# A change to a kernel

A Trainium2 kernel in raw Bass. Each change is traced through the code before it is run; then its result is given, and at the end why.

## The inputs

From the reference program:

~~~python
D_MODEL = 2048
BATCH = 1
SEQ = 1024
DEPTH = 1
DEC_BATCH = 8
DEC_SEQ = 16
PAST_LEN = 512
CHUNK = 64
Q_BLOCK = 128
EPS = 1e-6
D_CONV = D_MODEL // 2
CONV_WIDTH = 3
D_ATTN = D_MODEL - D_CONV
N_HEADS = 8
HEAD_DIM = D_ATTN // (2 * N_HEADS)
V_DIM = 2 * HEAD_DIM
D_PROJ = 3 * D_CONV + 3 * D_ATTN
SPLITS = (D_CONV, 2 * D_CONV, 3 * D_CONV, 3 * D_CONV + D_ATTN, 3 * D_CONV + 2 * D_ATTN)
N_GROUPS = 4
EXPERTS_PER_GROUP = 8
N_EXPERTS = N_GROUPS * EXPERTS_PER_GROUP
TOP_K = 2
D_EXPERT = 512
kernel_name = "hymba_conv_diffattn_hiermoe_stream_step"
_drawn_inputs = setup_inputs
def setup_inputs(seed: int = 0) -> dict:
    key = jax.random.key(seed)
    ks = jax.random.split(key, 24)
    nrm = lambda k, s, sc: jax.random.normal(k, s, jnp.float32) * sc
    L = DEPTH
    return {
        "x_prompt": nrm(ks[0], (BATCH, SEQ, D_MODEL), 1.0),
        "x_sample": nrm(ks[1], (DEC_BATCH, DEC_SEQ, D_MODEL), 1.0),
        "cache_k": nrm(ks[2], (L, DEC_BATCH, PAST_LEN, N_HEADS, 2, HEAD_DIM), 1.0),
        "cache_v": nrm(ks[3], (L, DEC_BATCH, PAST_LEN, N_HEADS, V_DIM), 1.0),
        "state_conv": nrm(ks[4], (L, DEC_BATCH, CONV_WIDTH - 1, D_CONV), 1.0),
        "norm_mix": 1.0 + nrm(ks[5], (L, D_MODEL), 0.02),
        "w_in": nrm(ks[6], (L, D_MODEL, D_PROJ), D_MODEL ** -0.5),
        "conv_w": nrm(ks[7], (L, CONV_WIDTH, D_CONV), CONV_WIDTH ** -0.5),
        "lambda_q1": nrm(ks[8], (L, HEAD_DIM), 0.1),
        "lambda_k1": nrm(ks[9], (L, HEAD_DIM), 0.1),
        "lambda_q2": nrm(ks[10], (L, HEAD_DIM), 0.1),
        "lambda_k2": nrm(ks[11], (L, HEAD_DIM), 0.1),
        "head_norm": 1.0 + nrm(ks[12], (L, V_DIM), 0.02),
        "w_out": nrm(ks[13], (L, D_MODEL, D_MODEL), D_MODEL ** -0.5),
        "norm_ffn": 1.0 + nrm(ks[14], (L, D_MODEL), 0.02),
        "w_router_group": nrm(ks[15], (L, D_MODEL, N_GROUPS), D_MODEL ** -0.5),
        "b_router_group": nrm(ks[16], (L, N_GROUPS), 0.01),
        "w_router_expert": nrm(ks[17], (L, D_MODEL, N_EXPERTS), D_MODEL ** -0.5),
        "b_router_expert": nrm(ks[18], (L, N_EXPERTS), 0.01),
        "w_expert_in": nrm(ks[19], (L, N_EXPERTS, D_MODEL, 2 * D_EXPERT), D_MODEL ** -0.5),
        "w_expert_out": nrm(ks[20], (L, N_EXPERTS, D_EXPERT, D_MODEL), D_EXPERT ** -0.5),
        "norm_final": 1.0 + nrm(ks[21], (D_MODEL,), 0.02),
    }
def setup_inputs(seed=0):
    import zlib
    import numpy as np
    out = dict(_drawn_inputs(seed))
    spreads = {}
    factors = {'lambda_k1': 6.625,
     'lambda_q2': 6.894,
     'head_norm': 9.5,
     'b_router_group': 15.372,
     'b_router_expert': 14.56,
     'norm_final': 7.59,
     'norm_ffn': 3.838}
    for name, (base, spread) in spreads.items():
        noise = np.random.default_rng([zlib.crc32(name.encode()), seed]).standard_normal(out[name].shape)
        drawn = base * np.exp(spread * noise) if base else spread * noise
        out[name] = __import__('jax').numpy.asarray(drawn.astype(out[name].dtype))
    for name, factor in factors.items():
        out[name] = (out[name] * factor).astype(out[name].dtype)
    return out
~~~

## The kernel

This version passes the check below. Parts that the changes do not touch are left out, as marked.

~~~python
from contextlib import ExitStack
import numpy as np
import concourse.bass as bass
from concourse import mybir
F32 = mybir.dt.float32
F32R = mybir.dt.float32r
I32 = mybir.dt.int32
U32 = mybir.dt.uint32
ALU = mybir.AluOpType
ACT = mybir.ActivationFunctionType
AX = mybir.AxisListType
ds = bass.ds
P = 128
D = 2048
PROMPT = 1024
STREAMS = 8
NEW = 16
PAST = 512
TOK = PROMPT + STREAMS * NEW
NT = TOK // P
KT = D // P
HALF = KT // 2
NB = 3
BLK = TOK // NB
DC = D // 2
CH = DC // P
HEADS = 8
DH = 64
VD = 128
SCALE = DH ** -0.5
LAM_INIT = 0.8 - 0.6
EPS = 1e-6
MASKED = -1e30
GROUPS = 4
PER = 8
EXPERTS = GROUPS * PER
# ... lines 37 to 43 left out
class Ctx:
    def __init__(self, nc, io):
        self.nc, self.io, self.in_use = nc, io, []
        self.passed = nc.alloc_semaphore("passed")
    def sem(self, name):
        self.in_use.append(self.nc.alloc_semaphore(name))
        return self.in_use[-1]
# ... lines 51 to 54 left out
    def start_at_one(self, eng, *sems):
        for sem in sems:
            eng.sem_inc(sem, 1)
    def hold(self, eng):
        eng.sem_inc(self.passed, 1)
    def sems(self, name, n):
        return [self.sem(f"{name}{i}") for i in range(n)]
def phase_norm(c, hT_hi, hT_lo):
    nc, io, sem = c.nc, c.io, c.sem
    SL = 3
    with ExitStack() as mem:
        x = mem.enter_context(nc.sbuf_tensor("n_x", [P, SL, D], F32))
        g = mem.enter_context(nc.sbuf_tensor("n_g", [P, D], F32))
        ssq = mem.enter_context(nc.sbuf_tensor("n_ssq", [P, SL], F32))
        rstd = mem.enter_context(nc.sbuf_tensor("n_rstd", [P, SL], F32))
        small = mem.enter_context(nc.sbuf_tensor("n_small", [19, DC], F32))
        junk = mem.enter_context(nc.psum_tensor("n_junk", [P, D], F32))
        tp = mem.enter_context(nc.psum_tensor("n_tp", [P, 4, 512], F32))
        x_loaded = c.sems("n_x_loaded", SL)
        x_done = c.sems("n_x_done", SL)
        g_loaded, squared, ms_done = sem("n_g_loaded"), sem("n_squared"), sem("n_ms_done")
        small_loaded, small_turned, small_kept = sem("n_small_loaded"), sem("n_small_turned"), sem("n_small_kept")
        rstd_done, h_ready, turned = sem("n_rstd_done"), sem("n_h_ready"), sem("n_turned")
        hi_done, lo_done, ident0, ident_ready = sem("n_hi_done"), sem("n_lo_done"), sem("n_ident0"), sem("n_ident_ready")
        lam_loaded, lam_step = sem("n_lam_loaded"), sem("n_lam_step")
        lam_exp = sem("n_lam_exp")
        lamb = mem.enter_context(nc.sbuf_tensor("n_lamb", [P, 4, DH], F32))
        lw = mem.enter_context(nc.sbuf_tensor("n_lw", [P, 8], F32))
        with nc.Block() as block:
            @block.sync
            def _(sp):
                sp.dma_start(g[:], io.norm_mix.to_broadcast([P, D])).then_inc(g_loaded, 16)
                with sp.Fori(0, NT // SL) as i:
                    for s in range(SL):
                        sp.wait_ge(x_done[s], i + 1)
# ... lines 90 to 96 stand in the diff
                pool.wait_ge(ident0, 1)
                pool.affine_select(out=c.ident[:], in_=c.ident[:], compare_op=ALU.not_equal, fill=1.0, base=0,
                                   pattern=[[-1, P]], channel_multiplier=1).then_inc(ident_ready, 1)
                pool.memset(c.eps[:], EPS).then_inc(ident_ready, 1)
            @block.scalar
            def _(act):
                def root(s, t):
                    act.activation(junk[:], x[:, s, :], ACT.Square, accum_out=ssq[:, s:s + 1]).then_inc(squared, 1)
                    act.wait_ge(squared, t + 1)
                    act.activation(ssq[:, s:s + 1], ssq[:, s:s + 1], ACT.Sqrt, bias=c.eps[:], scale=1.0 / D).then_inc(ms_done, 1)
                act.wait_ge(ident_ready, 2)
                act.wait_ge(x_loaded[0], 16)
                root(0, 0)
                def keep_hi(t, n):
                    for q in range(4):
                        act.wait_ge(turned, 4 * n + q + 1)
                        act.activation(hT_hi[:, 4 * q:4 * q + 4, ds(t * P, P)],
                                       tp[:, q, :].rearrange("p (a b) -> p a b", a=4), ACT.Copy).then_inc(hi_done, 1)
                with act.Fori(0, NT // SL - 1) as i:
# ... lines 116 to 131 left out
            def _(dve):
                dve.wait_ge(g_loaded, 16)
                with dve.Fori(0, NT // SL) as i:
                    for s in range(SL):
                        t = i * SL + s
                        dve.wait_ge(ms_done, t + 1)
                        dve.reciprocal(rstd[:, s:s + 1], ssq[:, s:s + 1]).then_inc(rstd_done, 1)
                        dve.wait_ge(rstd_done, t + 1)
                        dve.scalar_tensor_tensor(x[:, s, :], x[:, s, :], rstd[:, s:s + 1], g[:], ALU.mult,
                                                 ALU.mult).then_inc(h_ready, 1)
                        for q in range(4):
                            dve.wait_ge(hi_done, 4 * t + q + 1)
                            dve.tensor_tensor(hT_lo[:, 4 * q:4 * q + 4, ds(t * P, P)],
                                              tp[:, q, :].rearrange("p (a b) -> p a b", a=4),
                                              hT_hi[:, 4 * q:4 * q + 4, ds(t * P, P)], ALU.subtract).then_inc(lo_done, 1)
                dve.wait_ge(small_turned, 1)
                dve.tensor_copy(c.taps[:], tp[:, 0, 0:CH * 19].rearrange("p (a b) -> p a b", a=CH)).then_inc(small_kept, 1)
                dve.wait_ge(lam_loaded, 32)
                lv = lamb[:].rearrange("p (m a) d -> p m a d", m=2)
                dve.tensor_tensor(lv[:, :, 0, :], lv[:, :, 0, :], lv[:, :, 1, :], ALU.mult).then_inc(lam_step, 1)
                dve.wait_ge(lam_step, 1)
# ... lines 153 to 162 stand in the diff
                pe.wait_ge(ident_ready, 1)
                with pe.Fori(0, NT // SL) as i:
                    for s in range(SL):
                        t = i * SL + s
                        pe.wait_ge(h_ready, t + 1)
                        for q in range(4):
                            pe.wait_ge(lo_done, 4 * t + 1)
                            for j in range(4):
                                k = 4 * q + j
                                mm = pe.transpose(tp[:, q, j * P:(j + 1) * P], x[:, s, k * P:(k + 1) * P], c.ident[:])
                            mm.then_inc(turned, 1)
                        pe.wait_ge(turned, 4 * t + 4)
                        pe.sem_inc(x_done[s], 1)
                pe.wait_ge(small_loaded, 16)
                pe.wait_ge(lo_done, 4 * NT + 1)
                for j in range(CH):
                    mm = pe.transpose(tp[:, 0, j * 19:(j + 1) * 19], small[:, j * P:(j + 1) * P], c.ident[0:19, 0:19])
                mm.then_inc(small_turned, 1)
def weight_chunks(c, tag, w_raw, w_hi, w_lo):
# ... lines 182 to 189 left out
    def split_chunk(pool, n):
        for half in range(2):
            part = slice(half * HALF, (half + 1) * HALF)
# ... lines 193 to 216 left out
def phase_project(c, hT_hi, hT_lo):
    nc, io, sem = c.nc, c.io, c.sem
    NCONV = 3 * CH
    with ExitStack() as mem:
        def sb(name, shape, dt=F32):
            return mem.enter_context(nc.sbuf_tensor(name, shape, dt))
# ... lines 223 to 235 left out
        zeroed, step = sem("p_zeroed"), sem("p_conv_step")
# ... lines 237 to 243 left out
        with nc.Block() as block:
            @block.sync
            def _(sp):
                with sp.Fori(0, CH) as t:
                    for r, kind in enumerate((2, 1, 0)):
                        load(sp, t * 3 + r, lambda half: w[half, :, :, ds(t * P + kind * DC, P)])
                with sp.Fori(0, 3 * CH) as t:
                    load(sp, t + NCONV, lambda half: w[half, :, :, ds(t * P + 3 * DC, P)])
            @block.gpsimd
            def _(pool):
                pool.memset(up[:, 0:2], 0.0).then_inc(zeroed, 1)
                with pool.Fori(0, N) as n:
                    split_chunk(pool, n)
            @block.tensor
            def _(pe):
# ... lines 259 to 365 left out
            def _(act):
# ... lines 367 to 381 left out
                act.wait_ge(rows_stored, 16 * 2 * CH + 1)
                act.wait_ge(e_stored, 16 * 3 * CH + 1)
def head_norm(c, dve, o, square, ssq, rstd, step, n, root_ready):
    dve.wait_ge(root_ready, n + 1)
    dve.reciprocal(rstd[:], ssq[:]).then_inc(step, 1)
    dve.wait_ge(step, 4 * n + 3)
    dve.tensor_tensor(o[:], o[:], rstd[:].unsqueeze(2).to_broadcast([P, HEADS, VD]), ALU.mult).then_inc(step, 1)
    dve.wait_ge(step, 4 * n + 4)
def norm_sums(c, dve, o, square, ssq, step, n):
    dve.tensor_tensor(square[:], o[:], o[:], ALU.mult).then_inc(step, 1)
    dve.wait_ge(step, 4 * n + 1)
    dve.tensor_reduce(ssq[:], square[:], AX.X, ALU.add).then_inc(step, 1)
def phase_attend(c, a_hi, a_lo, o_hi, o_lo):
    nc, io, sem = c.nc, c.io, c.sem
    QT = PROMPT // P
    with ExitStack() as mem:
        def sb(name, shape, dt=F32):
            return mem.enter_context(nc.sbuf_tensor(name, shape, dt))
# ... lines 400 to 434 stand in the diff
                    pool.wait_ge(split_lo, t + 1)
                    pool.dma_start(a_raw[:], io.chunks[ds(t, 1), :, :].rearrange("a p n -> (a p) n")).then_inc(raw_loaded, 16)
                    pool.wait_ge(raw_loaded, 16 * (t + 1))
                    hi = a_hi[:, ds(t, 1), :].rearrange("p a b -> p (a b)")
# ... lines 439 to 549 stand in the diff
    KEYS = PAST + NEW
    PT = PAST // P
    with ExitStack() as mem:
        def sb(name, shape, dt=F32):
            return mem.enter_context(nc.sbuf_tensor(name, shape, dt))
        k = sb("d_k", [P, PT, DC])
        v = sb("d_v", [P, PT, DC])
        vn = sb("d_vn", [NEW, DC])
        kT = sb("d_kT", [P, HEADS, KEYS])
        qs = sb("d_q", [P, HEADS, P])
        qx = sb("d_qx", [P, HG, P])
        pr = sb("d_pr", [P, KEYS])
        mixer, mixl = sb("d_mixer", [P, HG * NEW]), sb("d_mixl", [P, HG * NEW])
        at = sb("d_at", [P, PT + 1, HG * NEW])
        orow = sb("d_orow", [NEW, DC])
        mx, nb, l, rl = (sb(f"d_{n}", [P, 1]) for n in ("mx", "nb", "l", "rl"))
        ssq, rstd = sb("d_ssq", [P, HEADS]), sb("d_rstd", [P, HEADS])
        o = k[:, 0, :].rearrange("p (a b) -> p a b", a=HEADS)
        square = k[:, 1, :].rearrange("p (a b) -> p a b", a=HEADS)
        t_ps = mem.enter_context(nc.psum_tensor("d_t", [P, 2, 512], F32))
        s_ps = mem.enter_context(nc.psum_tensor("d_s", [P, 1024], F32))
        at_ps = mem.enter_context(nc.psum_tensor("d_at_ps", [P, 512], F32))
        o_ps = mem.enter_context(nc.psum_tensor("d_o_ps", [P, 512], F32))
# ... lines 573 to 575 left out
        scores_done, step, exp_done, mixl_ready = sem("d_scores_done"), sem("d_step"), sem("d_exp_done"), sem("d_mixl_ready")
        at_done, at_kept, o_done, o_kept, o_stored = sem("d_at_done"), sem("d_at_kept"), sem("d_o_done"), sem("d_o_kept"), sem("d_o_stored")
        bias_ready = sem("d_bias_ready")
        o_loaded, nstep, root_ready, normed = sem("d_o_loaded"), sem("d_nstep"), sem("d_root_ready"), sem("d_normed")
        o_turned, hi_kept, lo_kept = sem("d_o_turned"), sem("d_hi_kept"), sem("d_lo_kept")
        G = HEADS // HG
        with nc.Block() as block:
            @block.sync
            def _(sp):
# ... lines 585 to 597 left out
            def _(pool):
                pool.memset(qx[:], 0.0).then_inc(qx_zeroed, 1)
            @block.tensor
            def _(pe):
# ... lines 602 to 646 left out
            def _(dve):
# ... lines 648 to 656 left out
                def spread_queries(b, hg, n):
                    dve.wait_ge(scores_done, n + 1)
                    for j in range(HG):
                        for m in range(2):
                            part = slice(m * DH, (m + 1) * DH)
# ... lines 662 to 664 left out
                with dve.Fori(0, STREAMS) as b:
                    spread_queries(b, 0, b * G)
                    for h in range(1, HEADS, 2):
                        dve.wait_ge(k_turned, b * HEADS + h + 2)
                        if h == 1:
                            dve.wait_ge(scores_done, b * G + 1)
                        dve.tensor_copy(kT[:, h, 0:PAST], t_ps[:, 1, :]).then_inc(kT_ready[1], 1)
                    for hg in range(G):
                        n = b * G + hg
                        dve.wait_ge(scores_done, n + 2)
                        dve.tensor_reduce(mx[:], s_ps[:, 0:KEYS], AX.X, ALU.max).then_inc(step, 1)
                        dve.wait_ge(step, 2 * n + 1)
                        dve.tensor_scalar(nb[:], mx[:], -SCALE, None, ALU.mult).then_inc(bias_ready, 1)
                        if hg == 0:
                            spread_queries(b, 1, n + 1)
                        dve.wait_ge(exp_done, n + 2)
                        dve.reciprocal(rl[:], l[:]).then_inc(step, 1)
                        dve.wait_ge(step, 2 * n + 2)
                        dve.tensor_scalar(mixl[:], mixer[:], rl[:], None, ALU.mult).then_inc(mixl_ready, 1)
                        dve.wait_ge(at_done, n + 2)
                        w = PT * HG * NEW
                        dve.tensor_copy(at[:, 0:PT, :].rearrange("p a b -> p (a b)"), at_ps[:, 0:w])
                        dve.tensor_copy(at[0:NEW, PT, :], at_ps[0:NEW, w:w + HG * NEW]).then_inc(at_kept, 1)
# ... lines 688 to 694 stand in the diff
                dve.wait_ge(lo_kept, 1)
            @block.scalar
            def _(act):
                with act.Fori(0, STREAMS) as b:
                    for h in range(0, HEADS, 2):
                        act.wait_ge(k_turned, b * HEADS + h + 2)
                        if h == 0:
                            act.wait_ge(scores_done, b * G + 1)
                        act.activation(kT[:, h, 0:PAST], t_ps[:, 0, :], ACT.Copy).then_inc(kT_ready[0], 1)
                    for hg in range(G):
                        n = b * G + hg
                        act.wait_ge(bias_ready, n + 1)
                        act.wait_ge(at_done, n + 1)
                        act.activation(pr[:], s_ps[:, 0:KEYS], ACT.Exp, bias=nb[:], scale=SCALE, accum_out=l[:]).then_inc(exp_done, 1)
# ... lines 709 to 711 left out
                        act.activation(orow[:, hg * 512:(hg + 1) * 512], o_ps[0:NEW, :], ACT.Copy).then_inc(o_kept, 1)
# ... lines 713 to 718 left out
def phase_mix_out(c, a_hi, a_lo, o_hi, o_lo):
    nc, io, sem = c.nc, c.io, c.sem
    with ExitStack() as mem:
        def sb(name, shape, dt=F32):
            return mem.enter_context(nc.sbuf_tensor(name, shape, dt))
# ... lines 724 to 737 left out
        with nc.Block() as block:
            @block.sync
            def _(sp):
                with sp.Fori(0, KT) as n:
                    load(sp, n, lambda half: w[half, :, :, ds(n * P, P)])
            @block.gpsimd
            def _(pool):
                with pool.Fori(0, KT) as n:
                    split_chunk(pool, n)
            @block.tensor
            def _(pe):
# ... lines 749 to 765 left out
            def _(dve):
# ... lines 767 to 772 left out
                def add_rows(m):
                    dve.wait_ge(x_loaded, 16 * (m + 1))
                    dve.wait_ge(rows_stored, 16 * m + 1)
                    for b in range(NB):
                        dve.wait_ge(e_turned, NB * m + b + 1)
                        add = dve.tensor_tensor(rows[:, b * NB:(b + 1) * NB, :],
# ... lines 779 to 787 left out
            def _(act):
                with act.Fori(0, KT) as n:
                    act.wait_ge(rows_ready, n + 1)
                    act.dma_start(x[:], x_cols[:, :, ds(n * P, P)]).then_inc(x_loaded, 16)
                    act.wait_ge(rows_ready, n + 2)
                    act.dma_start(x1_cols[:, :, ds(n * P, P)], rows[:]).then_inc(rows_stored, 16)
                act.wait_ge(rows_stored, 16 * KT + 1)
def phase_route(c):
    nc, io, sem = c.nc, c.io, c.sem
    SL = 3
    NP = TOPK * NT
    with ExitStack() as mem:
        def sb(name, shape, dt=F32):
            return mem.enter_context(nc.sbuf_tensor(name, shape, dt))
# ... lines 802 to 806 left out
        ssq, rstd = sb("r_ssq", [P, SL]), sb("r_rstd", [P, SL])
# ... lines 808 to 825 left out
        cum_ps = mem.enter_context(nc.psum_tensor("r_cum", [P, 2, 512], F32))
        x_loaded, x_turned, h_stored = c.sems("r_x_loaded", SL), c.sems("r_x_turned", SL), c.sems("r_h_stored", SL)
        params, squared, root_done, rstd_done = sem("r_params"), sem("r_squared"), sem("r_root_done"), sem("r_rstd_done")
        h_ready, turned, kept_a, kept_v = sem("r_h_ready"), sem("r_turned"), sem("r_kept_a"), sem("r_kept_v")
        logits_done, logits_kept = sem("r_logits_done"), sem("r_logits_kept")
        consts, step, gaps_ready, exps_done = sem("r_consts"), sem("r_step"), sem("r_gaps_ready"), sem("r_exps_done")
# ... lines 832 to 835 left out
            def _(sp):
                sp.dma_start(g[:], io.norm_ffn.to_broadcast([P, D])).then_inc(params, 16)
                sp.dma_start(wr[:], io.w_router.rearrange("(k p) n -> p k n", p=P)).then_inc(params, 16)
                sp.dma_start(br[:], io.b_router.to_broadcast([P, NR])).then_inc(params, 16)
                with sp.Fori(0, NT // SL) as i:
                    for s in range(SL):
                        sp.wait_ge(x_turned[s], i + 1)
                        c.hold(sp)
                        sp.wait_ge(h_stored[s], 16 * i + 1)
                        c.hold(sp)
                        sp.dma_start(x[:, s, :], io.x1[ds((i * SL + s) * P, P), :]).then_inc(x_loaded[s], 16)
# ... lines 847 to 871 left out
                def root(s, t):
                    act.activation(junk[:], x[:, s, :], ACT.Square, accum_out=ssq[:, s:s + 1]).then_inc(squared, 1)
                    act.wait_ge(squared, t + 1)
                    act.activation(ssq[:, s:s + 1], ssq[:, s:s + 1], ACT.Sqrt, bias=c.eps[:], scale=1.0 / D).then_inc(root_done, 1)
# ... lines 876 to 999 left out
def phase_experts(c):
    nc, io, sem = c.nc, c.io, c.sem
# ... lines 1002 to 1005 left out
    with ExitStack() as mem:
        def sb(name, shape, dt=F32):
            return mem.enter_context(nc.sbuf_tensor(name, shape, dt))
# ... lines 1009 to 1020 left out
        t_ps = mem.enter_context(nc.psum_tensor("e_t", [P, 2, 512], F32))
# ... lines 1022 to 1026 left out
        x_loaded, turned, t_hi, t_kept = sem("e_x_loaded"), sem("e_turned"), sem("e_t_hi"), c.sems("e_t_kept", 2)
# ... lines 1028 to 1038 left out
        with nc.Block() as block:
# ... lines 1040 to 1053 left out
                def body(t):
                    ex = sp.value_load(c.tile_expert[0:1, ds(t, 1)], min_val=0, max_val=EXPERTS - 1)
                    for u in range(AHEAD, UN):
                        load(t, ex, u)
                    nx = sp.value_load(c.tile_expert[0:1, ds(t + 1, 1)], min_val=0, max_val=EXPERTS - 1)
                    for u in range(AHEAD):
                        load(t + 1, nx, u)
                tiles(sp, body)
            @block.gpsimd
            def _(pool):
                def gather(t):
                    pool.wait_ge(idx_ready, t + 1)
                    c.hold(pool)
                    pool.indirect_dma_start(out=x[:], out_offset=None, in_=io.h2, in_offset=bass.IndirectOffsetOnAxis(
                        ap=gather_idx[:].bitcast(U32), axis=0)).then_inc(x_loaded, 16)
                gather(0)
                def body(t):
                    pool.wait_ge(turned, 5 * t + 4)
                    gather(t + 1)
                    pool.wait_ge(row_idx_ready, t + 1)
                    pool.wait_ge(y_kept_a, 2 * t + 2 + 1)
                    pool.wait_ge(y_kept_v, 2 * t + 2 + 1)
                    c.hold(pool)
                    pool.indirect_dma_start(out=io.expert_rows, out_offset=bass.IndirectOffsetOnAxis(ap=row_idx[:].bitcast(U32), axis=0),
                                            in_=y[:], in_offset=None, bounds_check=TOPK * TOK - 1, oob_is_err=False).then_inc(y_stored, 16)
                    pool.wait_ge(y_stored, 16 * t + 16)
                    pool.sem_inc(y_free, 1)
                count = tiles(pool, body)
                pool.wait_ge(y_stored, count * 16)
                pool.wait_ge(x_loaded, count * 16 + 16)
# ... lines 1084 to 1170 left out
            def _(dve):
# ... lines 1172 to 1187 left out
                def body(t):
# ... lines 1189 to 1209 left out
def phase_final(c):
    nc, io, sem = c.nc, c.io, c.sem
    SL = 3
    with ExitStack() as mem:
        def sb(name, shape, dt=F32):
            return mem.enter_context(nc.sbuf_tensor(name, shape, dt))
        x, r0, r1 = (sb(f"f_{n}", [P, SL, D]) for n in ("x", "r0", "r1"))
        g, junk = sb("f_g", [P, D]), sb("f_junk", [P, D])
        ssq, rstd = sb("f_ssq", [P, SL]), sb("f_rstd", [P, SL])
        loaded, stored = c.sems("f_loaded", SL), c.sems("f_stored", SL)
        g_loaded, step, summed = sem("f_g_loaded"), sem("f_step"), sem("f_summed")
        squared, root_done, rstd_done, ready = sem("f_squared"), sem("f_root_done"), sem("f_rstd_done"), sem("f_ready")
        with nc.Block() as block:
            @block.sync
            def _(sp):
                sp.dma_start(g[:], io.norm_final.to_broadcast([P, D])).then_inc(g_loaded, 16)
                with sp.Fori(0, NT // SL) as i:
                    for s in range(SL):
                        t = i * SL + s
                        sp.wait_ge(stored[s], 16 * i + 1)
                        sp.dma_start(x[:, s, :], io.x1[ds(t * P, P), :]).then_inc(loaded[s], 16)
                        sp.dma_start(r0[:, s, :], io.expert_rows[ds(t * P, P), :]).then_inc(loaded[s], 16)
                        sp.dma_start(r1[:, s, :], io.expert_rows[ds(t * P + TOK, P), :]).then_inc(loaded[s], 16)
            @block.vector
            def _(dve):
                def add(s, i, t):
# ... lines 1236 to 1239 left out
                def scale(s, t):
# ... lines 1241 to 1257 left out
            def _(act):
# ... lines 1259 to 1270 left out
class Dram:
    def __init__(self, x, cache_k, cache_v, small, norm_mix, w_in, lam, head_norm, w_out, norm_ffn, w_router, b_router,
                 w_ei, w_eo, norm_final, y_all, k_all, v_all, conv_all):
        self.x, self.cache_k, self.cache_v, self.small = x, cache_k, cache_v, small
        self.norm_mix, self.w_in, self.lam, self.head_norm, self.w_out = norm_mix, w_in, lam, head_norm, w_out
        self.norm_ffn, self.w_router, self.b_router, self.w_ei, self.w_eo = norm_ffn, w_router, b_router, w_ei, w_eo
        self.norm_final, self.y_all, self.k_all, self.v_all, self.conv_all = norm_final, y_all, k_all, v_all, conv_all
def build(nc, io):
    io.chunks = nc.dram_tensor("chunks", (3 * CH, P, TOK), F32).ap()
    io.o_new = nc.dram_tensor("o_new", (STREAMS * NEW, DC), F32).ap()
    io.x1 = nc.dram_tensor("x1", (TOK, D), F32).ap()
    io.h2 = nc.dram_tensor("h2", (TOK, D), F32).ap()
    io.slots = nc.dram_tensor("slots", ((MAXT + 1) * P, 4), I32).ap()
    io.expert_rows = nc.dram_tensor("expert_rows", (TOPK * TOK, D), F32).ap()
    with ExitStack() as stack:
        c = Ctx(nc, io)
        def sb(name, shape, dt=F32):
            return stack.enter_context(nc.sbuf_tensor(name, shape, dt))
        c.ident = sb("ident", [P, P])
# ... lines 1290 to 1296 stand in the diff
            hT_hi = mem.enter_context(nc.sbuf_tensor("hT_hi", [P, KT, TOK], F32R))
            hT_lo = mem.enter_context(nc.sbuf_tensor("hT_lo", [P, KT, TOK], F32R))
            phase_norm(c, hT_hi, hT_lo)
            phase_project(c, hT_hi, hT_lo)
        with ExitStack() as mem:
            def cat(name):
                return mem.enter_context(nc.sbuf_tensor(name, [P, CH, TOK], F32R))
            o_hi, o_lo = cat("o_hi"), cat("o_lo")
            phase_decode(c, o_hi, o_lo)
            a_hi, a_lo = cat("a_hi"), cat("a_lo")
            phase_attend(c, a_hi, a_lo, o_hi, o_lo)
            phase_mix_out(c, a_hi, a_lo, o_hi, o_lo)
# ... lines 1309 to 1312 left out
def kernel(x_prompt, x_sample, cache_k, cache_v, state_conv, norm_mix, w_in, conv_w, lambda_q1, lambda_k1, lambda_q2,
           lambda_k2, head_norm, w_out, norm_ffn, w_router_group, b_router_group, w_router_expert, b_router_expert,
# ... lines 1315 to 1318 left out
    arrays = dict(
# ... lines 1320 to 1326 left out
        head_norm=a(head_norm).reshape(1, VD),
# ... lines 1328 to 1353 left out
~~~

## The check

Each version is built for the chip and then run in the instruction-level simulator with its race detector on. The run must end, and the outputs must be finite and agree with the reference within bounds. A version can fail by a data race, a semaphore race, a deadlock, NaN or inf, wrong values, a read of memory that it has not written, or a refusal by the build. The simulator fills memory that was never written with NaN and refuses most reads of bytes that still belong to an earlier tile. The race detector takes semaphore waits and drains, with what follows from them, as order. Queue order serves between TensorE's matmuls and transposes, except in the row-tile case below; on another engine it does not order a compute instruction's write after an earlier compute instruction's read, whatever the distance. It also counts as data races, when nothing orders them, two engines on one PSUM bank and 32-partition quadrant, reads included; two matmuls from different row tiles of one tiling mode into one bank and quadrant; and two Pool instructions in which different Q7 cores both read or both write the same 16 partitions, the cores being counted from each operand's start partition. A wait on an engine's compute instruction covers its earlier compute instructions. Most reads of SBUF or PSUM bytes last written under another tensor's name are refused, padding included.

## Change 1, to the kernel above

~~~diff
--- before.py
+++ after.py
@@ -90,7 +90,7 @@
                         sp.dma_start(x[:, s, :], io.x[ds((i * SL + s) * P, P), :]).then_inc(x_loaded[s], 16)
                 sp.dma_start(small[:], io.small).then_inc(small_loaded, 16)
                 sp.dma_start(lamb[:].rearrange("p a b -> p (a b)"), io.lam.to_broadcast([P, 4 * DH])).then_inc(lam_loaded, 16)
-                sp.dma_start(c.hn[:, 0:VD], io.head_norm.to_broadcast([P, VD])).then_inc(lam_loaded, 16)
+                sp.dma_start(c.hn[:], io.head_norm.to_broadcast([P, VD])).then_inc(lam_loaded, 16)
             @block.gpsimd
             def _(pool):
                 pool.memset(c.ident[:], 0.0).then_inc(ident0, 1)
@@ -153,10 +153,7 @@
                 dve.tensor_reduce(lw[:, 0:2], lv[:, :, 0, :], AX.X, ALU.add).then_inc(lam_step, 1)
                 dve.wait_ge(lam_exp, 1)
                 dve.scalar_tensor_tensor(c.neglam[:], lw[:, 3:4], -LAM_INIT, lw[:, 2:3], ALU.add, ALU.subtract).then_inc(lam_step, 1)
-                dve.tensor_scalar(c.hn[:, 0:VD], c.hn[:, 0:VD], 1.0 - LAM_INIT, None, ALU.mult).then_inc(lam_step, 1)
-                dve.wait_ge(lam_step, 4)
-                for r in range(1, HEADS):
-                    dve.tensor_copy(c.hn[:, r * VD:(r + 1) * VD], c.hn[:, 0:VD]).then_inc(lam_step, 1)
+                dve.tensor_scalar(c.hn[:], c.hn[:], 1.0 - LAM_INIT, None, ALU.mult).then_inc(lam_step, 1)
             @block.tensor
             def _(pe):
                 c.start_at_one(pe, *x_done, lo_done)
@@ -400,35 +397,38 @@
         q = sb("a_q", [P, 2, PROMPT])
         k = sb("a_k", [P, 2, PROMPT])
         v = sb("a_v", [P, 2, QT, VD])
-        pr = sb("a_pr", [P, 2, PROMPT])
-        at = sb("a_at", [P, PROMPT])
-        o = sb("a_o", [P, QT, VD])
-        square = sb("a_square", [P, QT, VD])
-        mx, nb, l, rl, cf = (sb(f"a_{n}", [P, 2]) for n in ("mx", "nb", "l", "rl", "cf"))
+        pr = sb("a_pr", [P, 2, 2, PROMPT])
+        at = sb("a_at", [P, 2, PROMPT])
+        o = sb("a_o", [P, 2, QT, VD])
+        nb, l, rl = (sb(f"a_{n}", [P, 2, 2]) for n in ("nb", "l", "rl"))
+        mx, cf = sb("a_mx", [P, 2]), sb("a_cf", [P, 1])
         ssq, rstd = sb("a_ssq", [P, QT]), sb("a_rstd", [P, QT])
+        a_raw = sb("a_raw", [P, TOK])
+        square = a_raw[:, 0:QT * VD].rearrange("p (a b) -> p a b", a=QT)
         s_ps = mem.enter_context(nc.psum_tensor("a_s", [P, 2, PROMPT], F32))
-        t_ps = mem.enter_context(nc.psum_tensor("a_t", [P, PROMPT], F32))
+        t_ps = mem.enter_context(nc.psum_tensor("a_t", [P, 2, 512], F32))
         o_ps = mem.enter_context(nc.psum_tensor("a_o_ps", [P, 2, 512], F32))
         head_loaded, head_used = c.sems("a_head_loaded", 2), c.sems("a_head_used", 2)
-        scores_done, exp_done = sem("a_scores_done"), sem("a_exp_done")
-        step, bias_ready, mixed = sem("a_step"), sem("a_bias_ready"), sem("a_mixed")
-        turned, at_ready, pv_done, o_kept = sem("a_turned"), sem("a_at_ready"), sem("a_pv_done"), sem("a_o_kept")
-        nstep, root_ready, normed = sem("a_nstep"), sem("a_root_ready"), sem("a_normed")
-        sums_ready = sem("a_sums_ready")
-        o_turned, hi_kept, lo_kept = sem("a_o_turned"), sem("a_hi_kept"), sem("a_lo_kept")
-        a_raw = sb("a_raw", [P, TOK])
+        scores_done, exp_done, bias_ready = c.sems("a_scores_done", 2), c.sems("a_exp_done", 2), c.sems("a_bias_ready", 2)
+        step, mixed = sem("a_step"), sem("a_mixed")
+        turned, t_kept = c.sems("a_turned", 2), c.sems("a_t_kept", 2)
+        at_ready, pv_done, o_kept = sem("a_at_ready"), sem("a_pv_done"), sem("a_o_kept")
+        sums_ready, root_ready, rstd_ready, scaled, normed = (sem(f"a_{n}") for n in ("sums_ready", "root_ready", "rstd_ready", "scaled", "normed"))
+        squared, out_hi, out_done = sem("a_squared"), sem("a_out_hi"), sem("a_out_done")
         raw_loaded, split_hi, split_lo = sem("a_raw_loaded"), sem("a_split_hi"), sem("a_split_lo")
-        STEPS = 4
+        STEPS = 6
+        TURNS = {7: (0, 1), 0: (2,), 1: (3,), 2: (4,), "out": (5, 6), 3: (7,), 4: (8, 9), 5: (10, 11), 6: (12, 13)}
+        OUT_STEP = 3
+        def bank_use(h, turn):
+            missing = 1 if isinstance(h, int) and h == 0 and turn < TURNS["out"][0] else 2
+            return turn % 2, 7 * h + turn // 2 - missing
+        def blocks(i, n):
+            return range(4 * n, min(4 * n + 4, i + 1))
+        def pair(body, eng):
+            body(0, True)
+            with eng.Fori(1, HEADS // 2) as it:
+                body(it, False)
         with nc.Block() as block:
-            @block.sync
-            def _(sp):
-                with sp.Fori(0, HEADS // 2) as it:
-                    for s in range(2):
-                        h = 2 * it + s
-                        sp.wait_ge(head_used[s], it + 1)
-                        sp.dma_start(q[:, s, :], io.chunks[ds(h + CH, 1), :, 0:PROMPT].rearrange("a p n -> (a p) n")).then_inc(head_loaded[s], 16)
-                        sp.dma_start(k[:, s, :], io.chunks[ds(h + 2 * CH, 1), :, 0:PROMPT].rearrange("a p n -> (a p) n")).then_inc(head_loaded[s], 16)
-                        sp.dma_start(v[:, s, :, :], io.v_all[0:PROMPT, ds(h * VD, VD)].rearrange("(t p) e -> p t e", p=P)).then_inc(head_loaded[s], 16)
             @block.gpsimd
             def _(pool):
                 with pool.Fori(0, CH) as t:
@@ -439,111 +439,191 @@
                     pool.tensor_copy(hi, a_raw[:]).then_inc(split_hi, 1)
                     pool.wait_ge(split_hi, t + 1)
                     pool.tensor_tensor(a_lo[:, ds(t, 1), :].rearrange("p a b -> p (a b)"), a_raw[:], hi, ALU.subtract).then_inc(split_lo, 1)
+                pool.wait_ge(split_lo, CH + 1)
+                with pool.Fori(0, HEADS // 2) as it:
+                    for s in range(2):
+                        h = 2 * it + s
+                        pool.wait_ge(o_kept, QT * (h + 1))
+                        pool.tensor_tensor(square, o[:, s], o[:, s], ALU.mult).then_inc(squared, 1)
+                        pool.wait_ge(rstd_ready, h + 1)
+                        pool.tensor_tensor(o[:, s], o[:, s], rstd[:].unsqueeze(2).to_broadcast([P, QT, VD]), ALU.mult).then_inc(scaled, 1)
+                        pool.wait_ge(scaled, h + 1)
+                        pool.tensor_tensor(o[:, s], o[:, s], c.hn[:].unsqueeze(1).to_broadcast([P, QT, VD]), ALU.mult).then_inc(normed, 1)
+            @block.sync
+            def _(sp):
+                with sp.Fori(0, HEADS // 2) as it:
+                    for s in range(2):
+                        h = 2 * it + s
+                        sp.wait_ge(head_used[s], it + 1)
+                        c.hold(sp)
+                        sp.dma_start(q[:, s, :], io.chunks[ds(h + CH, 1), :, 0:PROMPT].rearrange("a p n -> (a p) n")).then_inc(head_loaded[s], 16)
+                        sp.dma_start(k[:, s, :], io.chunks[ds(h + 2 * CH, 1), :, 0:PROMPT].rearrange("a p n -> (a p) n")).then_inc(head_loaded[s], 16)
+                        sp.dma_start(v[:, s, :, :], io.v_all[0:PROMPT, ds(h * VD, VD)].rearrange("(t p) e -> p t e", p=P)).then_inc(head_loaded[s], 16)
             @block.tensor
             def _(pe):
-                c.start_at_one(pe, *head_used, exp_done, at_ready, o_kept, turned, pv_done, split_lo)
+                c.start_at_one(pe, *head_used, *exp_done, *t_kept, split_lo)
                 def scores(s, i, g):
-                    pe.wait_ge(exp_done, 2 * g + 1)
                     for m in range(2):
+                        pe.wait_ge(exp_done[m], g + 1)
                         for b in range(0, P * (i + 1), 512):
                             e = min(b + 512, P * (i + 1))
                             mm = pe.matmul(s_ps[:, m, b:e], q[m * DH:(m + 1) * DH, s, i * P:(i + 1) * P],
                                            k[m * DH:(m + 1) * DH, s, b:e], start=True, stop=True)
-                    mm.then_inc(scores_done, 1)
-                def weigh_values(s, i, g):
+                        mm.then_inc(scores_done[m], 1)
+                def turn(i, h, g):
                     pe.wait_ge(mixed, g + 1)
+                    for n, at_turn in enumerate(TURNS[i]):
+                        bank, before = bank_use(h, at_turn)
+                        pe.wait_ge(t_kept[bank], before + 1)
+                        for j in blocks(i, n):
+                            mm = pe.transpose(t_ps[:, bank, (j % 4) * P:(j % 4 + 1) * P], pr[:, i % 2, 0, j * P:(j + 1) * P],
+                                              c.ident[:])
+                        mm.then_inc(turned[bank], 1)
+                def weigh(s, i, g):
                     pe.wait_ge(at_ready, g + 1)
                     for j in range(i + 1):
-                        mm = pe.transpose(t_ps[:, j * P:(j + 1) * P], pr[:, 0, j * P:(j + 1) * P], c.ident[:])
-                    mm.then_inc(turned, 1)
-                    pe.wait_ge(at_ready, g + 2)
-                    if i % 2 == 0:
-                        pe.wait_ge(o_kept, (g - i % 2 if i else g) + 1)
-                    for j in range(i + 1):
-                        mm = pe.matmul(o_ps[:, i % 2, 0:VD], at[:, j * P:(j + 1) * P], v[:, s, j, :], start=(j == 0), stop=(j == i))
+                        mm = pe.matmul(o_ps[:, i % 2, 0:VD], at[:, i % 2, j * P:(j + 1) * P], v[:, s, j, :], start=(j == 0), stop=(j == i))
                     mm.then_inc(pv_done, 1)
-                with pe.Fori(0, HEADS // 2) as it:
+                def turn_out(h, s):
+                    pe.wait_ge(normed, h)
+                    for n, at_turn in enumerate(TURNS["out"]):
+                        bank, before = bank_use(h, at_turn)
+                        pe.wait_ge(t_kept[bank], before + 1)
+                        for j in range(4):
+                            mm = pe.transpose(t_ps[:, bank, j * P:(j + 1) * P], o[:, s, 4 * n + j, :], c.ident[:])
+                        mm.then_inc(turned[bank], 1)
+                def body(it, first):
                     for s in range(2):
                         h = 2 * it + s
+                        start = first and s == 0
                         pe.wait_ge(head_loaded[s], 48 * (it + 1))
-                        scores(s, 0, h * QT)
                         for i in range(QT):
-                            if i + 1 < QT:
-                                scores(s, i + 1, h * QT + i + 1)
-                            weigh_values(s, i, h * QT + i)
-                        pe.wait_ge(pv_done, (h + 1) * QT + 1)
-                        pe.sem_inc(head_used[s], 1)
-                        pe.wait_ge(normed, h + 1)
-                        for j in range(QT):
-                            mm = pe.transpose(t_ps[:, j * P:(j + 1) * P], o[:, j, :], c.ident[:])
-                        mm.then_inc(o_turned, 1)
-                        pe.wait_ge(lo_kept, h + 1)
+                            g = h * QT + i
+                            scores(s, i, g)
+                            if not (start and i < 2):
+                                weigh(s if i >= 2 else 1 - s, (i - 2) % QT, g - 2)
+                            if i == 1 and not start:
+                                pe.wait_ge(pv_done, g - 1)
+                                pe.sem_inc(head_used[1 - s], 1)
+                            if not (start and i == 0):
+                                turn((i - 1) % QT, h, g - 1)
+                            if i == OUT_STEP and not start:
+                                turn_out(h, 1 - s)
+                pair(body, pe)
+                n = HEADS * QT
+                weigh(1, QT - 2, n - 2)
+                turn(QT - 1, HEADS, n - 1)
+                weigh(1, QT - 1, n - 1)
+                turn_out(HEADS, 1)
             @block.vector
             def _(dve):
-                def soft_bias(i, g):
+                def bias(i, g):
                     w = P * (i + 1)
-                    dve.wait_ge(scores_done, g + 1)
-                    dve.memset(s_ps[0:P // 2, :, w - P // 2:w], MASKED).then_inc(step, 1)
-                    dve.wait_ge(step, STEPS * g + 1)
-                    dve.tensor_reduce(mx[:], s_ps[:, :, 0:w], AX.X, ALU.max).then_inc(step, 1)
-                    dve.wait_ge(step, STEPS * g + 2)
-                    dve.wait_ge(exp_done, 2 * g + 1)
-                    dve.tensor_scalar(nb[:], mx[:], -SCALE, None, ALU.mult).then_inc(bias_ready, 1)
-                def mix(i, g):
-                    w = P * (i + 1)
-                    dve.wait_ge(exp_done, 2 * g + 2 + 1)
-                    dve.reciprocal(rl[:], l[:]).then_inc(step, 1)
-                    dve.wait_ge(step, STEPS * g + 3)
-                    dve.tensor_scalar(cf[:, 0:1], rl[:, 1:2], l[:, 0:1], c.neglam[:], ALU.mult, ALU.mult).then_inc(step, 1)
-                    dve.wait_ge(step, STEPS * g + 4)
-                    dve.scalar_tensor_tensor(pr[:, 0, 0:w], pr[:, 1, 0:w], cf[:, 0:1], pr[:, 0, 0:w], ALU.mult, ALU.add).then_inc(mixed, 1)
-                def keep_o(i, g):
-                    dve.wait_ge(pv_done, g + 2)
-                    dve.tensor_scalar(o[:, i, :], o_ps[:, i % 2, 0:VD], rl[:, 0:1], None, ALU.mult).then_inc(o_kept, 1)
-                with dve.Fori(0, HEADS // 2) as it:
+                    for m in range(2):
+                        dve.wait_ge(scores_done[m], g + 1)
+                        dve.memset(s_ps[0:P // 2, m, w - P // 2:w], MASKED).then_inc(step, 1)
+                        dve.wait_ge(step, STEPS * g + 2 * m + 1)
+                        dve.tensor_reduce(mx[:, m:m + 1], s_ps[:, m, 0:w], AX.X, ALU.max).then_inc(step, 1)
+                        dve.wait_ge(step, STEPS * g + 2 * m + 2)
+                        dve.tensor_scalar(nb[:, i % 2, m:m + 1], mx[:, m:m + 1], -SCALE, None, ALU.mult).then_inc(bias_ready[m], 1)
+                def mix(i, g, kept):
+                    w, s = P * (i + 1), i % 2
+                    if kept:
+                        dve.wait_ge(o_kept, g - 1)
+                    for m in range(2):
+                        dve.wait_ge(exp_done[m], g + 2)
+                    dve.reciprocal(rl[:, s, :], l[:, s, :]).then_inc(step, 1)
+                    dve.wait_ge(step, STEPS * g + 5)
+                    dve.tensor_scalar(cf[:], rl[:, s, 1:2], l[:, s, 0:1], c.neglam[:], ALU.mult, ALU.mult).then_inc(step, 1)
+                    dve.wait_ge(step, STEPS * g + 6)
+                    dve.scalar_tensor_tensor(pr[:, s, 0, 0:w], pr[:, s, 1, 0:w], cf[:], pr[:, s, 0, 0:w], ALU.mult, ALU.add).then_inc(mixed, 1)
+                def keep_o(i, g, s, turned_out=None):
+                    dve.wait_ge(pv_done, g + 1)
+                    if turned_out is not None:
+                        dve.wait_ge(out_done, turned_out)
+                    dve.tensor_scalar(o[:, s, i, :], o_ps[:, i % 2, 0:VD], rl[:, i % 2, 0:1], None, ALU.mult).then_inc(o_kept, 1)
+                def sums(h):
+                    dve.wait_ge(squared, h)
+                    dve.tensor_reduce(ssq[:], square, AX.X, ALU.add).then_inc(sums_ready, 1)
+                def inverse(h):
+                    dve.wait_ge(root_ready, h)
+                    dve.reciprocal(rstd[:], ssq[:]).then_inc(rstd_ready, 1)
+                def out_lo(h):
+                    for n, at_turn in enumerate(TURNS["out"]):
+                        bank, _ = bank_use(0, at_turn)
+                        part = slice(n * 512, (n + 1) * 512)
+                        dve.wait_ge(out_hi, 2 * h - 1 + n)
+                        dve.tensor_tensor(o_lo[:, ds(h - 1, 1), part].rearrange("p a b -> p (a b)"), t_ps[:, bank, :],
+                                          o_hi[:, ds(h - 1, 1), part].rearrange("p a b -> p (a b)"), ALU.subtract).then_inc(t_kept[bank], 1)
+                def body(it, first):
                     for s in range(2):
                         h = 2 * it + s
-                        soft_bias(0, h * QT)
+                        start = first and s == 0
                         for i in range(QT):
                             g = h * QT + i
-                            mix(i, g)
-                            if i + 1 < QT:
-                                soft_bias(i + 1, g + 1)
-                            keep_o(i, g)
-                        dve.wait_ge(o_kept, (h + 1) * QT + 1)
-                        norm_sums(c, dve, o, square, ssq, nstep, h)
-                        head_norm(c, dve, o, square, ssq, rstd, nstep, h, root_ready)
-                        dve.tensor_tensor(o[:].rearrange("p a b -> p (a b)"), o[:].rearrange("p a b -> p (a b)"), c.hn[:],
-                                          ALU.mult).then_inc(normed, 1)
-                        dve.wait_ge(hi_kept, h + 1)
-                        dve.tensor_tensor(o_lo[:, ds(h, 1), 0:PROMPT].rearrange("p a b -> p (a b)"), t_ps[:],
-                                          o_hi[:, ds(h, 1), 0:PROMPT].rearrange("p a b -> p (a b)"),
-                                          ALU.subtract).then_inc(lo_kept, 1)
+                            bias(i, g)
+                            if not (start and i < 2):
+                                keep_o((i - 2) % QT, g - 2, s if i >= 2 else 1 - s, h - 1 if i == 2 and not first else None)
+                            if i == OUT_STEP and not start:
+                                inverse(h)
+                            mix(i, g, not (start and i < 2))
+                            if not start:
+                                if i == 2:
+                                    sums(h)
+                                if i == OUT_STEP + 1:
+                                    out_lo(h)
+                pair(body, dve)
+                n = HEADS * QT
+                keep_o(QT - 2, n - 2, 1)
+                keep_o(QT - 1, n - 1, 1)
+                sums(HEADS)
+                inverse(HEADS)
+                out_lo(HEADS)
             @block.scalar
             def _(act):
                 def exponentials(i, g):
-                    w = P * (i + 1)
-                    act.wait_ge(bias_ready, g + 1)
-                    act.wait_ge(turned, g + 1)
+                    w, s = P * (i + 1), i % 2
                     for m in range(2):
-                        act.activation(pr[:, m, 0:w], s_ps[:, m, 0:w], ACT.Exp, bias=nb[:, m:m + 1], scale=SCALE,
-                                       accum_out=l[:, m:m + 1]).then_inc(exp_done, 1)
-                def keep_at(i, g):
-                    act.wait_ge(turned, g + 2)
-                    act.wait_ge(pv_done, g + 1)
-                    act.activation(at[:, 0:P * (i + 1)], t_ps[:, 0:P * (i + 1)], ACT.Copy).then_inc(at_ready, 1)
-                with act.Fori(0, HEADS // 2) as it:
+                        act.wait_ge(bias_ready[m], g + 1)
+                        act.activation(pr[:, s, m, 0:w], s_ps[:, m, 0:w], ACT.Exp, bias=nb[:, s, m:m + 1], scale=SCALE,
+                                       accum_out=l[:, s, m:m + 1]).then_inc(exp_done[m], 1)
+                def keep_at(i, h):
+                    for n, at_turn in enumerate(TURNS[i]):
+                        bank, before = bank_use(h, at_turn)
+                        act.wait_ge(turned[bank], before + 1)
+                        w = P * len(blocks(i, n))
+                        act.activation(at[:, i % 2, n * 512:n * 512 + w], t_ps[:, bank, 0:w], ACT.Copy).then_inc(t_kept[bank], 1)
+                    act.wait_ge(t_kept[bank], before + 2)
+                    act.sem_inc(at_ready, 1)
+                def root(h):
+                    act.wait_ge(sums_ready, h)
+                    act.activation(ssq[:], ssq[:], ACT.Sqrt, bias=c.eps[:], scale=1.0 / VD).then_inc(root_ready, 1)
+                def keep_out(h):
+                    for n, at_turn in enumerate(TURNS["out"]):
+                        bank, before = bank_use(h, at_turn)
+                        act.wait_ge(turned[bank], before + 1)
+                        act.activation(o_hi[:, ds(h - 1, 1), n * 512:(n + 1) * 512].rearrange("p a b -> p (a b)"),
+                                       t_ps[:, bank, :], ACT.Copy).then_inc(out_hi, 1)
+                    act.wait_ge(out_hi, 2 * h)
+                    act.sem_inc(out_done, 1)
+                def body(it, first):
                     for s in range(2):
                         h = 2 * it + s
+                        start = first and s == 0
                         for i in range(QT):
                             g = h * QT + i
-                            act.wait_ge(o_kept, g + 1)
                             exponentials(i, g)
-                            keep_at(i, g)
-                        act.wait_ge(nstep, 4 * h + 2)
-                        act.activation(ssq[:], ssq[:], ACT.Sqrt, bias=c.eps[:], scale=1.0 / VD).then_inc(root_ready, 1)
-                        act.wait_ge(o_turned, h + 1)
-                        act.activation(o_hi[:, ds(h, 1), 0:PROMPT].rearrange("p a b -> p (a b)"), t_ps[:], ACT.Copy).then_inc(hi_kept, 1)
+                            if not (start and i == 0):
+                                keep_at((i - 1) % QT, h)
+                            if not start:
+                                if i == 2:
+                                    root(h)
+                                if i == OUT_STEP:
+                                    keep_out(h)
+                pair(body, act)
+                keep_at(QT - 1, HEADS)
+                root(HEADS)
+                keep_out(HEADS)
 def phase_decode(c, o_hi, o_lo):
     nc, io, sem = c.nc, c.io, c.sem
     HG = 4
@@ -688,7 +768,7 @@
                 dve.wait_ge(o_loaded, 16)
                 norm_sums(c, dve, o, square, ssq, nstep, 0)
                 head_norm(c, dve, o, square, ssq, rstd, nstep, 0, root_ready)
-                dve.tensor_tensor(k[:, 0, :], k[:, 0, :], c.hn[:], ALU.mult).then_inc(normed, 1)
+                dve.tensor_tensor(o[:], o[:], c.hn[:].unsqueeze(1).to_broadcast([P, HEADS, VD]), ALU.mult).then_inc(normed, 1)
                 dve.wait_ge(hi_kept, 1)
                 dve.tensor_tensor(o_lo[:, :, PROMPT:TOK], s_ps[:].rearrange("p (h n) -> p h n", h=HEADS),
                                   o_hi[:, :, PROMPT:TOK], ALU.subtract).then_inc(lo_kept, 1)
@@ -1290,7 +1370,7 @@
         c.eps = sb("eps", [P, 1])
         c.taps = sb("taps", [P, CH, 2 * STREAMS + 3])
         c.neglam = sb("neglam", [P, 1])
-        c.hn = sb("hn", [P, HEADS * VD])
+        c.hn = sb("hn", [P, VD])
         c.tile_expert = sb("tile_expert", [1, MAXT + 1], I32)
         c.tile_count = sb("tile_count", [1, 1], I32)
         with ExitStack() as mem:
~~~

### Trace

1. The hunks, in order.
- `phase_norm` sync: the `c.hn` load fills the whole tensor, now [P, VD].
- `phase_norm` vector: the seven copies and `wait_ge(lam_step, 4)` go; one scaling stays.
- `phase_attend` buffers: `pr` gains a slot dimension, `at` and `o` double, and `square` becomes a view of `a_raw`. `t_ps` becomes two named banks. Semaphores become per-map or per-bank, and `TURNS`, `bank_use`, `blocks` and `pair` are new.
- Engine bodies: Pool takes the squares and scalings. The other engines run a software pipeline whose first pair is peeled, followed by a tail.
- `phase_decode`: the head-norm product uses a broadcast `c.hn`.
- `build`: `c.hn` shrinks to [P, VD].

2. Space in bytes per partition. `o_hi`, `o_lo`, `a_hi`, `a_lo` take 4 x 36864 = 147456. `q`, `k`, `v` take 24576, `pr` 16384, `at` 8192, `o` 8192, `a_raw` 4608, and the small tiles 124. That makes 209532. The constants `ident`, `eps`, `taps`, `neglam`, `hn`, `tile_count` add 512 + 4 + 608 + 4 + 512 + 4 = 1644, giving 211176. `tile_expert` adds 4(MAXT+1), and MAXT's line is left out. The Trainium skill's SBUF page gives about 208 KiB usable, so roughly 1,600 bytes remain for it and for padding. That fits for any plausible tile count. PSUM: `s_ps` 4 banks, `t_ps` 2, `o_ps` 2, exactly 8.

3. `c.hn`. Does a removed wait expose the scaling? It follows `dve.wait_ge(lam_loaded, 32)` and nothing in that body reads `hn` afterwards. Later uses broadcast [P, VD] to [P, 8, VD]; both are SBUF operands, legal on Pool and VectorE. In decode, `head_norm` ends with `wait_ge(step, 4 * n + 4)`, which orders `o[:]` before the product. Closed.

4. `square` on `a_raw`. Could Pool overwrite `a_raw` while the last split reads it? `split_lo` starts at 1 and eight splits bring it to 9; `pool.wait_ge(split_lo, CH + 1)` is 9. The name is the same tensor's, so its reads are of its own bytes. For head h+1, Pool has already passed `rstd_ready` at h+1, and `inverse` follows `sums`, so VectorE has finished with the previous square.

5. `pr`, `l`, `nb`, `rl`, `cf`. Exponential g reuses slot g%2. ScalarE's preceding `keep_at` waited for tile g-2's turns, so TensorE has read that slot. `bias_ready[m]` at g+1 comes from a VectorE instruction after mix(g-1), so its reads of `l` and `pr` are covered. `rl` slot g%2 is rewritten after `dve.wait_ge(o_kept, g - 1)`, which counts keep_o(g-2). `cf` is reused after `exp_done[m]` reaches g+2, which passes through the same VectorE instruction. `step` runs six per tile: bias 1 to 4, mix 5 and 6, matching `STEPS = 6`.

6. `s_ps` and `o_ps` banks. `scores` waits `exp_done[m]` at g+1, that is exponential g-1 plus the initial one. Weigh(g) follows turn(g), which waited for mix(g), itself after keep_o(g-2). The o bank is therefore free. Both close.

7. `o` slots. Head h at i=2 rewrites `o[:, s]`. Outside the first pair it waits `out_done` at h-1, meaning head h-2 has been turned and kept. keep_o for tiles 6 and 7 carries slot `1 - s`, matching the previous head. Pool's `o_kept` count `QT * (h + 1)` covers all eight tiles.

8. Transpose banks in the main loop. Even turns use bank 0, odd turns bank 1.
- Head 0, bank 1 uses turns 3, 7, 9, 11, 13. `bank_use` gives before = 0, 1, 2, 3, 4: turn 3 has 1-1, turn 7 has 3-2, and so on.
- Head 0, bank 0 uses turns 2, 4, 8, 10, 12, giving 0, 1, 2, 3, 4.
- Head 1 turn 0 gives 7+0-2 = 5, after five uses. Turn 13 gives 7+6-2 = 11, after eleven.
- Head 7 turn 13 gives 49+6-2 = 53, so 54 uses per bank are complete after it.

The two turns absent per bank in head 0 are exactly the `missing` 2, so the loop closes.

9. Does the loop cycle at the output step? At i=3 TensorE finishes scores(3), weigh(1) and turn(2) before `turn_out` waits for `normed`. VectorE has by then run `sums` at i=2 and runs `inverse` before mix(3); ScalarE's `root` lies at i=2. Pool can finish and TensorE proceeds. At i=4, turn(3) needs bank 1 back from `out_lo`, which needs mix(4), exponential 4 and scores(4), all issued earlier. No cycle.

10. The tail. TensorE runs `turn(QT - 1, HEADS, n - 1)`: turns 0 and 1 with h=8. Before is 56+0-2 = 54 on each bank, matching step 8; the waits are for 55 = 1 + 54. `keep_at(QT - 1, HEADS)` then brings `t_kept[0]` and `t_kept[1]` to 56.

11. Next is `turn_out(HEADS, 1)`, with turns 5 and 6 at h=8. Does its count allow for turns 2, 3 and 4, which the tail never performs? Turn 5: bank 1, `7 * h + turn // 2 - missing` = 56 + 2 - 2 = 56, so `pe.wait_ge(t_kept[bank], before + 1)` asks for 57. Bank 1 has had 54 uses in the loop and turn 1 in the tail: 55, plus the initial one, 56. Turn 3 would have supplied the missing increment.

12. Can another increment supply it? `t_kept` is raised only by `start_at_one`, `keep_at` and `out_lo`. ScalarE's last `keep_at` is the one counted. The only remaining `out_lo(HEADS)` waits `out_hi` at 2*8-1 = 15 while seven heads have produced 14. The 15th comes from `keep_out(HEADS)`, which waits `turned[1]` at 57. `turned[1]` stands at 55 and rises next only in the blocked `turn_out`. TensorE, ScalarE and VectorE all stop. `missing` is 2 here because h is 8; its other value, 1, is for h=0 only.

13. Bank 0 shows the same offset: turn 6 gives 56+3-2 = 57 and asks for 58 against 56. The gap is in counts, not timing.

14. Weighing. Space, constants, slot reuse and the peeled loop close at the lines above. The final head's output transposes wait for bank releases belonging to turns that never run, on every schedule. Forecast: the kernel hangs in the attention tail, with TensorE waiting for `t_kept[1]` to reach 57.

Verdict before the run: it deadlocks (chance of passing: 3 in 100).

### Result

The version deadlocked.

~~~text
DeadlockException: Deadlock detected!
simulate(): machine quiescent with 25 timeline(s) still parked — deadlock:
  core 0 I-2905: parked on SemWait { wait: SyncWait { sync_type: semaphore, id: 187, ant_name: Some("a_t_kept1"), wait_mode: sem_ge_imm, wait_value: Some(57), wait_reg: None }, receive_overhead_ns: 29 }
  core 0 I-3970: parked on SemWait { wait: SyncWait { sync_type: semaphore, id: 197, ant_name: Some("a_out_hi"), wait_mode: sem_ge_imm, wait_value: Some(15), wait_reg: None }, receive_overhead_ns: 7 }
  core 0 I-4399: parked on SemWait { wait: SyncWait { sync_type: semaphore, id: 185, ant_name: Some("a_turned1"), wait_mode: sem_ge_imm, wait_value: Some(57), wait_reg: None }, receive_overhead_ns: 8 }
[cut]
~~~

## Trying a fix

Step 11 of the trace found this fault, and step 12 the rest of the ring: I-2905 on `a_t_kept1` at 57, I-4399 on `a_turned1` at 57 and I-3970 on `a_out_hi` at 15. `bank_use` must count only turns run, for both banks and for TensorE and ScalarE alike.

~~~diff
--- before.py
+++ after.py
@@ -422,4 +422,6 @@
         def bank_use(h, turn):
             missing = 1 if isinstance(h, int) and h == 0 and turn < TURNS["out"][0] else 2
+            if isinstance(h, int) and h == HEADS and turn >= TURNS["out"][0]:
+                missing += sum(t % 2 == turn % 2 for t in range(TURNS[0][0], TURNS["out"][0]))
             return turn % 2, 7 * h + turn // 2 - missing
         def blocks(i, n):
~~~

In the tail `missing` becomes 3 for turn 5 and 4 for turn 6, so `before` is 55 on both banks. TensorE asks `t_kept` for 56, which `keep_at` reaches; `keep_out` asks `turned` for 56, which the output transposes supply. Loop heads and tail turns 0 and 1 keep their counts. The remaining risk is a race or a wrong value that the hang hid; the printed slot and bank reuse shows none, so a pass is likely. Chance of passing: 88 in 100.

The patched version passed the check.

The pass confirms that the tail's two output turns now find reachable counts on both banks. It is a cure: `bank_use` changes only for h = 8 from turn 5 on, so no wait or access is added or dropped, and no overlap or part of the change is given up. The change's hunks passed only together, so none is proven alone. The patched version was not run on a chip.

## Why change 1 failed

The deciding rule comes from the code: a wait's count must be reachable from the increments that run, so a formula over turn numbers must not count the turns that a peeled head or a tail omits. The earlier kernel had no turn numbering: `o_turned`, `hi_kept` and `lo_kept` advanced once per head, whichever head it was.

A chip would hang too, since the count is unreachable on any schedule; the Trainium skill's hang page lists unsatisfiable semaphore waits as a cause.

The trace in hindsight. Steps 11 and 12 decided it and hold. The message prints the counts asked for; the count of 56 reached is worked out from the code. Step 1 overstates with "The other engines run a software pipeline": SyncE keeps a plain loop with no peeled pair and no tail. Step 13 is false in "Bank 0 shows the same offset": bank 0 would ask for 58 against 56, short by two because turns 2 and 4 are both missing, while bank 1 is short by one. Step 2 rested on the left-out `MAXT`; the runs settle that the kernel builds and fits. The patched version's pass, with slots, banks and the peeled loop unchanged, settles for the simulator the closings of steps 3 to 9.

To carry over. When a software pipeline computes semaphore counts from a turn's position in a full iteration, recount them for every peeled part, head or tail, where some turns do not run, against the increments actually issued on each semaphore.
